# A change to a kernel

A Trainium2 kernel in raw Bass. Each change is traced through the code before it is run; then its result is given, and at the end why.

## The inputs

From the reference program:

~~~python
D_MODEL = 2048
BATCH = 1
SEQ = 256
DEPTH = 1
DIFF_V_DIM = 128
DIFF_QK_DIM = 64
DIFF_WIDTH = D_MODEL // 2
DIFF_HEADS = DIFF_WIDTH // DIFF_V_DIM
FOX_HEAD_DIM = 128
FOX_WIDTH = D_MODEL // 2
FOX_HEADS = FOX_WIDTH // FOX_HEAD_DIM
ROPE_THETA = 500000.0
ROPE_DIM = DIFF_QK_DIM // 4
BLOCK_Q = 128
EPS = 1e-6
SPLIT_SIZES = (
    DIFF_HEADS * 2 * DIFF_QK_DIM,
    DIFF_HEADS * 2 * DIFF_QK_DIM,
    DIFF_WIDTH,
    DIFF_WIDTH,
    FOX_WIDTH,
    FOX_WIDTH,
    FOX_WIDTH,
    FOX_WIDTH,
    FOX_HEADS,
    D_MODEL,
    D_MODEL,
)
N_IN = sum(SPLIT_SIZES)
kernel_name = "hybrid_diffattn_fox_gated_block"
_drawn_inputs = setup_inputs
def setup_inputs(seed: int = 0) -> dict:
    key = jax.random.key(seed)
    ks = jax.random.split(key, 14)
    f32 = jnp.float32
    x = jax.random.normal(ks[0], (BATCH, SEQ, D_MODEL), f32)
    g_norm = 1.0 + 0.02 * jax.random.normal(ks[1], (DEPTH, D_MODEL), f32)
    w_in = jax.random.normal(ks[2], (DEPTH, D_MODEL, N_IN), f32) * D_MODEL ** -0.5
    lambda_q1 = 0.1 * jax.random.normal(ks[3], (DEPTH, DIFF_QK_DIM), f32)
    lambda_k1 = 0.1 * jax.random.normal(ks[4], (DEPTH, DIFF_QK_DIM), f32)
    lambda_q2 = 0.1 * jax.random.normal(ks[5], (DEPTH, DIFF_QK_DIM), f32)
    lambda_k2 = 0.1 * jax.random.normal(ks[6], (DEPTH, DIFF_QK_DIM), f32)
    g_subln = 1.0 + 0.02 * jax.random.normal(ks[7], (DEPTH, DIFF_V_DIM), f32)
    b_forget = jax.random.uniform(ks[8], (DEPTH, FOX_HEADS), f32, minval=1.0, maxval=4.0)
    w_proj_a = jax.random.normal(ks[9], (DEPTH, DIFF_WIDTH, D_MODEL), f32) * DIFF_WIDTH ** -0.5
    w_proj_b = jax.random.normal(ks[10], (DEPTH, FOX_WIDTH, D_MODEL), f32) * FOX_WIDTH ** -0.5
    w_out = jax.random.normal(ks[11], (DEPTH, D_MODEL, D_MODEL), f32) * D_MODEL ** -0.5
    g_final = 1.0 + 0.02 * jax.random.normal(ks[12], (D_MODEL,), f32)
    return {"x": x, "g_norm": g_norm, "w_in": w_in,
            "lambda_q1": lambda_q1, "lambda_k1": lambda_k1,
            "lambda_q2": lambda_q2, "lambda_k2": lambda_k2,
            "g_subln": g_subln, "b_forget": b_forget,
            "w_proj_a": w_proj_a, "w_proj_b": w_proj_b, "w_out": w_out,
            "g_final": g_final}
def setup_inputs(seed=0):
    import zlib
    import numpy as np
    out = dict(_drawn_inputs(seed))
    spreads = {}
    factors = {'g_norm': 4.816,
     'lambda_q1': 8.0,
     'lambda_k1': 5.904,
     'lambda_q2': 8.0,
     'lambda_k2': 2.718,
     'g_subln': 8.0,
     'g_final': 2.903}
    for name, (base, spread) in spreads.items():
        noise = np.random.default_rng([zlib.crc32(name.encode()), seed]).standard_normal(out[name].shape)
        drawn = base * np.exp(spread * noise) if base else spread * noise
        out[name] = __import__('jax').numpy.asarray(drawn.astype(out[name].dtype))
    for name, factor in factors.items():
        out[name] = (out[name] * factor).astype(out[name].dtype)
    return out
~~~

## The kernel

This version passes the check below. Parts that the changes do not touch are left out, as marked.

~~~python
import math
import numpy as np
import concourse.bass as bass
from concourse import mybir
from contextlib import ExitStack
P = 128
D_MODEL = 2048
SEQ = 256
M_TILES = SEQ // P
KT = D_MODEL // P
HEADS = 8
HD = 128
QK = 64
WIDTH = 1024
ROPE_HALF = 8
EPS = 1e-6
NEG = -3.0e38
LAM_INIT = 0.8 - 0.6 * math.exp(-0.3 * 0)
CHUNK = 512
RING = 4
TILES = 8
SPLIT_AHEAD = 4
DIFF_COL = 0
FOX_COL = 4 * WIDTH
FL_COL = 8 * WIDTH
MERGE_COL = FL_COL + HEADS
Q_OFF, K_OFF, V_OFF, G_OFF = 0, WIDTH, 2 * WIDTH, 3 * WIDTH
C_ZERO, C_MASK, C_TRI, C_COS, C_SIN, C_SEL, C_ALL = 0, P, 2 * P, 3 * P, 3 * P + 16, 3 * P + 32, 3 * P + 40
def build(nc, x, g_norm, w_in, lq1, lk1, lq2, lk2, g_subln, b_forget, w_a, w_b, w_out, g_final,
# ... lines 30 to 32 left out
    ALU = mybir.AluOpType
    ACT = mybir.ActivationFunctionType
    AX = mybir.AxisListType
    ds = bass.ds
# ... lines 37 to 42 left out
    c_rows_dram = nc.dram_tensor("c_rows_dram", [HEADS, SEQ], fp32, kind="Internal").ap()
    ctx = ExitStack()
    with ctx:
        def sb(name, shape, dt=fp32):
            return ctx.enter_context(nc.sbuf_tensor(name, shape, dt))
        def bank(name):
            return ctx.enter_context(nc.psum_tensor(name, [P, 512], fp32))
        def sem(name):
            return ctx.enter_context(nc.semaphore(name))
# ... lines 52 to 54 left out
        hT_hi = sb("hT_hi", [P, KT, SEQ], fp32r)
        hT_lo = sb("hT_lo", [P, KT, SEQ], fp32r)
        fox_z = sb("fox_z", [P, M_TILES, 4 * WIDTH])
        diff_z = sb("diff_z", [P, M_TILES, 4 * WIDTH])
# ... lines 59 to 76 left out
        c_nat = sb("c_nat", [P, M_TILES, HEADS])
        c_neg = sb("c_neg", [HEADS, SEQ])
        qkv_nat = sb("qkv_nat", [P, M_TILES, 3, HD])
        qkT_hi = sb("qkT_hi", [P, 2, SEQ], fp32r)
        qkT_lo = sb("qkT_lo", [P, 2, SEQ], fp32r)
        v_hi = sb("v_hi", [P, M_TILES, HD], fp32r)
        v_lo = sb("v_lo", [P, M_TILES, HD], fp32r)
        bias = sb("bias", [P, 3 * P])
        probs = sb("probs", [P, 2, 3 * P])
        wait_slot = sb("wait_slot", [P, 1])
        row_max = sb("row_max", [P, 4])
        neg_max = sb("neg_max", [P, 4])
        sums = sb("sums", [P, 4])
        inv = sb("inv", [P, 4])
        pT_hi = sb("pT_hi", [P, 3 * P], fp32r)
        pT_lo = sb("pT_lo", [P, 3 * P], fp32r)
        gate_tanh = sb("gate_tanh", [P, M_TILES, HD])
        gate = sb("gate", [P, M_TILES, HD])
        og = sb("og", [P, M_TILES, HD])
        o_ssq = sb("o_ssq", [P, M_TILES])
        o_ms = sb("o_ms", [P, M_TILES])
        o_rstd = sb("o_rstd", [P, M_TILES])
# ... lines 99 to 106 left out
        ones = early[:, 4 * P:5 * P]
        gn_rows = early[0:KT, 5 * P:6 * P]
        flT = early[0:2 * HEADS, 6 * P:6 * P + SEQ]
        wfl_parts = qkT_hi[:].rearrange("p i n -> p (i n)")[:, 0:KT * 2 * HEADS + P - 2 * HEADS]
        wfl_v = wfl_parts[:, 0:KT * 2 * HEADS].rearrange("p (k c) -> p k c", c=2 * HEADS)
        mask = consts[:, C_MASK:C_MASK + P]
        zero_mask = consts[:, C_ZERO:C_ZERO + 2 * P]
# ... lines 114 to 124 left out
        Z = [bank(f"Z{i}") for i in range(4)]
        A, B, C, Dk = bank("A"), bank("B"), bank("C"), bank("Dk")
        T_BANKS = [A, B, C, Dk]
        SMALL = 16 * 7
        raw_loaded = [sem(f"raw_loaded{i}") for i in range(RING)]
        hi_ready, lo_ready, w_used = sem("hi_ready"), sem("lo_ready"), sem("w_used")
# ... lines 131 to 138 left out
        wfl_hi_ready, wfl_ready = sem("wfl_hi_ready"), sem("wfl_ready")
        flT_done, flT_ready = sem("flT_done"), sem("flT_ready")
# ... lines 141 to 144 left out
        act_step, dve_step, pool_step = sem("act_step"), sem("dve_step"), sem("pool_step")
        scale_ready, tanh_ready = sem("scale_ready"), sem("tanh_ready")
        qkv_ready, bias_ready = sem("qkv_ready"), sem("bias_ready")
        v_hi_ready, v_ready = sem("v_hi_ready"), sem("v_ready")
        qkT_done, qkT_hi_ready, qkT_ready = sem("qkT_done"), sem("qkT_hi_ready"), sem("qkT_ready")
        scores_done, max_ready, exp_done, probs_ready = sem("scores_done"), sem("max_ready"), sem("exp_done"), sem("probs_ready")
        pT_done, pT_hi_ready, pT_ready, o_done = sem("pT_done"), sem("pT_hi_ready"), sem("pT_ready"), sem("o_done")
        o_ms_ready = sem("o_ms_ready")
        o_squared, o_rstd_ready, og_ready = sem("o_squared"), sem("o_rstd_ready"), sem("og_ready")
        oT_done, oT_hi_ready, oT_lo_ready = sem("oT_done"), sem("oT_hi_ready"), sem("oT_lo_ready")
# ... lines 155 to 163 left out
            def load(c, j, src):
                if not (isinstance(c, int) and 8 * c + j < RING):
                    sp.wait_ge(lo_ready, 8 * c + (j - RING + 1))
                sp.dma_start(w_raw[:, j % RING], src).then_inc(raw_loaded[j % RING], 16)
# ... lines 168 to 195 left out
        def _(pe):
            def split_product(acc, a_hi, a_lo, b_hi, b_lo, first, last):
                pe.matmul(acc, a_hi, b_hi, start=first, stop=False)
                pe.matmul(acc, a_hi, b_lo, start=False, stop=False)
                return pe.matmul(acc, a_lo, b_hi, start=False, stop=last)
            def tile(c, j, pair, stat_hi, stat_lo, k0, first, last):
                pe.wait_ge(hi_ready, 8 * c + (j + 1))
                pe.wait_ge(lo_ready, 8 * c + (j + 1))
                for kk in range(2):
                    for m in range(M_TILES):
                        tok = slice(m * P, (m + 1) * P)
                        mm = split_product(Z[2 * pair + m][:], stat_hi[:, k0 + kk, tok], stat_lo[:, k0 + kk, tok],
                                           w_hi[:, j % RING, kk], w_lo[:, j % RING, kk], first and kk == 0, last and kk == 1)
                mm.then_inc(w_used, 1)
            def banks_free(fill):
                pe.wait_ge(evac[0], fill - 1)
                pe.wait_ge(evac[1], fill - 1)
            def z_tile(c, j, pair):
                tile(c, j, pair, hT_hi, hT_lo, 2 * j, j == 0, j == TILES - 1)
            def x_transposes(j):
                pe.wait_ge(x_loaded[j], 16)
                if j == 3:
                    pe.wait_ge(g_col_ready, 1)
                if j >= 4:
                    pe.wait_ge(xl_ready, j - 3)
                for kk in range(2):
                    for m in range(M_TILES):
                        k = 2 * j + kk
                        mm = pe.transpose(T_BANKS[j % 4][:, (2 * kk + m) * P:(2 * kk + m + 1) * P],
                                          x_sb[:, m, k * P:(k + 1) * P], ident[:])
                mm.then_inc(xT_done, 1)
            def head_transposes(g):
                pe.wait_ge(qkv_ready, g + 1)
                for i in range(2):
                    for m in range(M_TILES):
                        mm = pe.transpose(A[:, (2 * i + m) * P:(2 * i + m + 1) * P], qkv_nat[:, m, i, :], ident[:])
                mm.then_inc(qkT_done, 1)
            def scores(g, maps):
                pe.wait_ge(qkT_ready, g + 1)
                for i in range(maps):
                    part = slice(0, P) if maps == 1 else slice(i * QK, (i + 1) * QK)
                    for q, keys, cols in ((slice(0, P), slice(0, P), slice(0, P)),
                                          (slice(P, 2 * P), slice(0, 2 * P), slice(P, 3 * P))):
                        mm = split_product((B, C)[i][:, cols], qkT_hi[part, 0, q], qkT_lo[part, 0, q],
                                           qkT_hi[part, 1, keys], qkT_lo[part, 1, keys], True, True)
                mm.then_inc(scores_done, 1)
            def prob_transposes(ready, count):
                pe.wait_ge(ready, count)
                for b in range(3):
                    mm = pe.transpose(Dk[:, b * P:(b + 1) * P], probs[:, 0, b * P:(b + 1) * P], ident[:])
                mm.then_inc(pT_done, 1)
            def values(g):
                pe.wait_ge(v_ready, g + 1)
                pe.wait_ge(pT_ready, g + 1)
                for b, (q, k) in enumerate(((0, 0), (1, 0), (1, 1))):
                    cols = slice(b * P, (b + 1) * P)
                    mm = split_product(A[:, q * P:(q + 1) * P], pT_hi[:, cols], pT_lo[:, cols],
                                       v_hi[:, k, :], v_lo[:, k, :], b < 2, b != 1)
                mm.then_inc(o_done, 1)
            def gated_transposes(g):
                pe.wait_ge(og_ready, g + 1)
                for m in range(M_TILES):
                    mm = pe.transpose(Dk[:, m * P:(m + 1) * P], og[:, m, :], ident[:])
                mm.then_inc(oT_done, 1)
            def merged_transposes(n):
                pe.wait_ge(m_ready, n + 1)
                for i in range(4):
                    for m in range(M_TILES):
                        mm = pe.transpose((A, B)[i // 2][:, (2 * (i % 2) + m) * P:(2 * (i % 2) + m + 1) * P],
                                          m_a[:, m, i * P:(i + 1) * P], ident[:])
                mm.then_inc(mT_done, 1)
            pe.wait_ge(ident_ready, 2)
            pe.wait_ge(gn_loaded, 16)
            pe.matmul(Dk[:, 0:KT], gn_rows, ident[0:KT, 0:KT], start=True, stop=True).then_inc(gT_done, 1)
            x_transposes(0)
            x_transposes(1)
# ... lines 272 to 274 left out
                z_tile(0, j, 0)
                if j + 2 < TILES:
                    x_transposes(j + 2)
            pe.wait_ge(wfl_ready, 3)
            for k in range(KT):
                for n, part in enumerate((hT_hi, hT_lo)):
                    mm = pe.matmul(A[:, 0:SEQ], wfl_parts[:, 2 * HEADS * k:2 * HEADS * k + P], part[:, k, :],
                                   start=(k == 0 and n == 0), stop=(k == KT - 1 and n == 1))
            mm.then_inc(flT_done, 1)
            for j in range(TILES):
                z_tile(1, j, 1)
                if j == 0:
                    pe.wait_ge(flT_ready, 1)
                    pe.wait_ge(small_loaded, SMALL)
                    for m in range(M_TILES):
                        mm = pe.matmul(B[:, m * HEADS:(m + 1) * HEADS], flT[:, m * P:(m + 1) * P], sum_parts, start=True, stop=True)
                    mm.then_inc(fl_done, 1)
                if j == 2:
                    pe.wait_ge(log_f_ready, 1)
                    pe.wait_ge(pool_const, 2)
                    pe.matmul(B[:, 0:HEADS], tri, log_f[:, 0, :], start=True, stop=True)
                    pe.matmul(B[:, HEADS:2 * HEADS], ones, log_f[:, 0, :], start=True, stop=False)
                    pe.matmul(B[:, HEADS:2 * HEADS], tri, log_f[:, 1, :], start=False, stop=True).then_inc(c_done, 1)
                if j == 4:
                    pe.wait_ge(c_nat_ready, 1)
                    for m in range(M_TILES):
                        mm = pe.matmul(C[0:HEADS, m * P:(m + 1) * P], c_nat[:, m, :], ident[:], start=True, stop=True)
                    mm.then_inc(cT_done, 1)
            with pe.Fori(1, 4) as i:
                for half in range(2):
# ... lines 305 to 340 left out
            def projection(n):
                for j in range(TILES):
                    if j % 4 == 0:
                        banks_free(2 * n + (24 + j // 4))
                    if j < 4 and isinstance(n, int):
                        pe.wait_ge(oT_lo_ready, HEADS + 2 * j + 2)
                    tile(n + 24, j, j // 4, oT_hi, oT_lo, (HEADS if j < 4 else 0) + 2 * (j % 4), j % 4 == 0, j % 4 == 3)
                    if j == 1 and not isinstance(n, int):
                        merged_transposes(n - 1)
# ... lines 350 to 375 left out
        def _(act):
            def split(c, j):
                act.wait_ge(w_used, 8 * c + (j + 1))
                act.wait_ge(raw_loaded[j % RING], 32 * c + (16 * (2 + (j >= 4))))
                act.activation(w_hi[:, j % RING], w_raw[:, j % RING], ACT.Copy).then_inc(hi_ready, 1)
            def evacuate(c, half, z, col):
                act.wait_ge(w_used, 8 * c + 8)
                act.activation(z[:, 0, ds(col, CHUNK)], Z[2 * half][:], ACT.Copy, scale=rstd[:, 0:1]).then_inc(evac[0], 1)
            def x_part(j):
                act.wait_ge(xT_done, j + 1)
                for kk in range(2):
                    k = 2 * j + kk
                    ins = act.activation(hT_hi[:, k, :], T_BANKS[j % 4][:, kk * SEQ:(kk + 1) * SEQ], ACT.Copy,
                                         scale=g_col[:, k:k + 1])
                ins.then_inc(xh_ready, 1)
# ... lines 391 to 396 left out
            for j in range(TILES):
                if j < 4:
                    x_part(j + 4)
                if j in (4, 5):
                    m = j - 4
                    act.activation(square_out[:, m, :], x_sb[:, m, :], ACT.Square, accum_out=ssq[:, m:m + 1]).then_inc(x_squared, 1)
                if j == 6:
                    act.wait_ge(wfl_loaded, 16)
                    act.activation(wfl_v[:, :, 0:HEADS], wfl, ACT.Copy).then_inc(wfl_hi_ready, 1)
                split(0, j)
            act.wait_ge(rstd_ready, 1)
            evacuate(0, 0, fox_z, 0)
            for j in range(TILES):
                if j == 0:
                    act.wait_ge(fl_ready, 1)
                    act.activation(fl_abs[:], fl[:], ACT.Abs).then_inc(act_step, 1)
                    act.wait_ge(act_step, 1)
                    act.activation(fl_abs[:], fl_abs[:], ACT.Exp, scale=-1.0).then_inc(act_step, 1)
                    act.wait_ge(act_step, 2)
                    act.activation(fl_abs[:], fl_abs[:], ACT.Ln, bias=1.0).then_inc(softplus_ready, 1)
# ... lines 417 to 424 left out
                    for j in range(TILES):
                        split(c, j)
                    evacuate(c, half, fox_z, c * CHUNK)
            def qkT_hi_part(g, q_scale):
                act.wait_ge(qkT_done, g + 1)
                if q_scale is None:
                    act.activation(qkT_hi[:].rearrange("p i n -> p (i n)"), A[:], ACT.Copy).then_inc(qkT_hi_ready, 1)
                else:
                    act.activation(qkT_hi[:, 0, :], A[:, 0:SEQ], ACT.Copy, scale=q_scale)
                    act.activation(qkT_hi[:, 1, :], A[:, SEQ:2 * SEQ], ACT.Copy).then_inc(qkT_hi_ready, 1)
            def pT_hi_part(g):
                act.wait_ge(pT_done, g + 1)
                act.activation(pT_hi[:], Dk[:, 0:3 * P], ACT.Copy).then_inc(pT_hi_ready, 1)
            def tanh(z, h, n):
                act.wait_ge(evac[0], n)
                act.wait_ge(evac[1], n)
                act.activation(gate_tanh[:], z[:, :, ds(h * HD + G_OFF, HD)], ACT.Tanh, scale=0.5).then_inc(tanh_ready, 1)
            def exps(g, maps, scale):
                act.wait_ge(max_ready, g + 1)
                for i in range(maps):
                    act.activation(probs[:, i, 0:P], probs[:, i, 0:P], ACT.Exp, bias=neg_max[:, 2 * i:2 * i + 1],
                                   scale=scale, accum_out=sums[:, 2 * i:2 * i + 1])
                    ins = act.activation(probs[:, i, P:3 * P], probs[:, i, P:3 * P], ACT.Exp,
                                         bias=neg_max[:, 2 * i + 1:2 * i + 2], scale=scale,
                                         accum_out=sums[:, 2 * i + 1:2 * i + 2])
                ins.then_inc(exp_done, 1)
            def gated_hi(g, branch):
                act.wait_ge(oT_done, g + 1)
                act.activation(oT_hi[:, ds(g, 1), :], Dk[:, 0:SEQ].rearrange("p (a n) -> p a n", a=1), ACT.Copy,
                               scale=o_scale[:, branch:branch + 1]).then_inc(oT_hi_ready, 1)
            act.wait_ge(scale_ready, 2)
            with act.Fori(4, 8) as i:
                for half in range(2):
                    c = 2 * i + half
                    for j in range(TILES):
                        if j == 0:
                            qkT_hi_part(c - 8, HD ** -0.5)
                        if j == 4:
                            pT_hi_part(c - 8)
                        if j == 7:
                            gated_hi(c - 8, 0)
                        split(c, j)
# ... lines 467 to 471 left out
            with act.Fori(8, 12) as i:
                for half in range(2):
                    c = 2 * i + half
                    for j in range(TILES):
                        if j == 0:
                            qkT_hi_part(c - 8, None)
                        if j == 4:
                            pT_hi_part(c - 8)
                        if j == 5:
                            act.wait_ge(o_done, c - 7)
                            for m in range(M_TILES):
                                ins = act.activation(gate_tanh[:, m, :], A[:, m * P:(m + 1) * P], ACT.Square,
                                                     accum_out=o_ssq[:, m:m + 1])
                            ins.then_inc(o_squared, 1)
                        if j == 7:
                            gated_hi(c - 8, 1)
# ... lines 488 to 493 left out
            def merged_hi(n):
                act.wait_ge(mT_done, n + 1)
                for b in range(2):
                    act.activation(hT_hi[:, ds(4 * n + 2 * b, 2), :], (A, B)[b][:].rearrange("p (a n) -> p a n", a=2),
                                   ACT.Copy, scale=0.5).then_inc(mT_hi_ready, 1)
            def projection(n):
                for j in range(TILES):
                    if j < 2:
                        z = fox_z[:, :, ds(n * CHUNK + j * D_MODEL, CHUNK)]
                        act.activation(z, z, ACT.Tanh, scale=0.5).then_inc(merge_tanh, 1)
                    if j == 2 and not isinstance(n, int):
                        merged_hi(n - 1)
                    split(n + 24, j)
# ... lines 507 to 511 left out
            def square(m, n):
                act.wait_ge(evac[m], 33 + n)
                act.activation(fox_z[:, 1, m * D_MODEL + n * CHUNK:m * D_MODEL + (n + 1) * CHUNK], y_sb[:, m, n * CHUNK:(n + 1) * CHUNK],
                               ACT.Square, accum_out=y_ssq[:, m, n:n + 1]).then_inc(y_squared, 1)
# ... lines 516 to 538 left out
        def _(dve):
            step = [0]
            def chained(ins):
                step[0] += 1
                ins.then_inc(dve_step, 1)
                dve.wait_ge(dve_step, step[0])
            def split(c, j):
                dve.wait_ge(hi_ready, 8 * c + (j + 5))
                dve.tensor_tensor(w_lo[:, j % RING], w_raw[:, j % RING], w_hi[:, j % RING].bitcast(fp32),
                                  ALU.subtract).then_inc(lo_ready, 1)
            def evacuate(c, half, z, col):
                dve.wait_ge(w_used, 8 * c + 8)
                dve.tensor_scalar(z[:, 1, ds(col, CHUNK)], Z[2 * half + 1][:], rstd[:, 1:2], None,
                                  ALU.mult).then_inc(evac[1], 1)
            def x_part(j):
                dve.wait_ge(xh_ready, j + 1)
                for kk in range(2):
                    k = 2 * j + kk
                    ins = dve.scalar_tensor_tensor(hT_lo[:, k, :], T_BANKS[j % 4][:, kk * SEQ:(kk + 1) * SEQ],
                                                   g_col[:, k:k + 1], hT_hi[:, k, :].bitcast(fp32), ALU.mult, ALU.subtract)
                ins.then_inc(xl_ready, 1)
# ... lines 560 to 580 left out
            for j in range(TILES):
# ... lines 582 to 596 left out
                if j == 4:
                    dve.wait_ge(cT_done, 1)
                    dve.tensor_scalar(c_neg[:], C[0:HEADS, 0:SEQ], -1.0, None, ALU.mult).then_inc(c_neg_ready, 1)
                if j == 5:
                    for i in range(2):
                        dve.tensor_tensor_reduce(lam_tmp[:, i], lam_in[:, 2 * i, :], lam_in[:, 2 * i + 1, :], 1.0, 0.0,
                                                 ALU.mult, ALU.add, lam_dot[:, i:i + 1]).then_inc(lam_dots, 1)
                if j == 7:
                    dve.wait_ge(lam_exps, 1)
                    chained(dve.tensor_tensor(neg_lam[:], lam_exp[:, 1:2], lam_exp[:, 0:1], ALU.subtract))
                    dve.tensor_scalar(neg_lam[:], neg_lam[:], -LAM_INIT, None, ALU.add).then_inc(lam_ready, 1)
                    dve.tensor_scalar(o_scale[:, 1:2], o_scale[:, 1:2], 0.5 * (1.0 - LAM_INIT), None, ALU.mult).then_inc(scale_ready, 1)
                split(1, j)
            evacuate(1, 1, fox_z, CHUNK)
# ... lines 611 to 616 left out
            def masked_max(S, i, add0, add1):
                if i == 0:
                    dve.memset(wait_slot[:], 0.0)
                dve.tensor_tensor_reduce(probs[:, i, 0:P], S[:, 0:P], add0, 1.0, NEG, ALU.add, ALU.max,
                                         row_max[:, 2 * i:2 * i + 1]).then_inc(dve_step, 1)
                dve.tensor_tensor_reduce(probs[:, i, P:3 * P], S[:, P:3 * P], add1, 1.0, NEG, ALU.add, ALU.max,
                                         row_max[:, 2 * i + 1:2 * i + 2]).then_inc(dve_step, 1)
            def qkT_lo_part(g, q_scale):
                dve.wait_ge(qkT_hi_ready, g + 1)
                if q_scale is None:
                    dve.tensor_tensor(qkT_lo[:].rearrange("p i n -> p (i n)"), A[:],
                                      qkT_hi[:].rearrange("p i n -> p (i n)").bitcast(fp32), ALU.subtract).then_inc(qkT_ready, 1)
                else:
                    dve.scalar_tensor_tensor(qkT_lo[:, 0, :], A[:, 0:SEQ], q_scale, qkT_hi[:, 0, :].bitcast(fp32),
                                             ALU.mult, ALU.subtract)
                    dve.tensor_tensor(qkT_lo[:, 1, :], A[:, SEQ:2 * SEQ], qkT_hi[:, 1, :].bitcast(fp32),
                                      ALU.subtract).then_inc(qkT_ready, 1)
            def pT_lo_part(g):
                dve.wait_ge(pT_hi_ready, g + 1)
                dve.tensor_tensor(pT_lo[:], Dk[:, 0:3 * P], pT_hi[:].bitcast(fp32), ALU.subtract).then_inc(pT_ready, 1)
            def gate_product(z, h, g):
                dve.wait_ge(tanh_ready, g + 1)
                dve.scalar_tensor_tensor(gate[:], gate_tanh[:], 1.0, z[:, :, ds(h * HD + G_OFF, HD)],
                                         ALU.add, ALU.mult).then_inc(dve_step, 1)
            def gated_lo(g, branch):
                dve.wait_ge(oT_hi_ready, g + 1)
                dve.scalar_tensor_tensor(oT_lo[:, ds(g, 1), :], Dk[:, 0:SEQ].rearrange("p (a n) -> p a n", a=1),
                                         o_scale[:, branch:branch + 1], oT_hi[:, ds(g, 1), :].bitcast(fp32),
                                         ALU.mult, ALU.subtract).then_inc(oT_lo_ready, 1)
            s0 = step[0]
            with dve.Fori(4, 8) as i:
                for half in range(2):
                    c = 2 * i + half
                    steps = 3 * c + (s0 - 24)
                    for j in range(TILES):
                        if j == 0:
                            qkT_lo_part(c - 8, HD ** -0.5)
                        if j == 1:
                            dve.wait_ge(scores_done, c - 7)
                            dve.wait_ge(bias_ready, 2 * c - 14)
                            masked_max(B, 0, bias[:, 0:P], bias[:, P:3 * P])
                            dve.wait_ge(dve_step, steps + 2)
                            dve.tensor_scalar(neg_max[:, 0:2], row_max[:, 0:2], -1.0, None, ALU.mult).then_inc(max_ready, 1)
                        if j == 3:
                            dve.wait_ge(exp_done, c - 7)
                            dve.reciprocal(inv[:, 0:2], sums[:, 0:2])
                            gate_product(fox_z, c - 8, c - 8)
                        if j == 4:
                            pT_lo_part(c - 8)
                        if j == 5:
                            dve.wait_ge(o_done, c - 7)
                            dve.wait_ge(dve_step, steps + 3)
                            for m in range(M_TILES):
                                ins = dve.scalar_tensor_tensor(og[:, m, :], A[:, m * P:(m + 1) * P], inv[:, m:m + 1],
                                                               gate[:, m, :], ALU.mult, ALU.mult)
                            ins.then_inc(og_ready, 1)
                        if j == 7:
                            gated_lo(c - 8, 0)
# ... lines 675 to 677 left out
            with dve.Fori(8, 12) as i:
                for half in range(2):
                    c = 2 * i + half
                    steps = 9 * c + (s1 - 144)
                    for j in range(TILES):
                        if j == 0:
                            qkT_lo_part(c - 8, None)
                        if j == 1:
                            dve.wait_ge(scores_done, c - 7)
                            for mp, S in enumerate((B, C)):
                                masked_max(S, mp, mask, zero_mask)
                            dve.wait_ge(dve_step, steps + 4)
                            dve.tensor_scalar(neg_max[:], row_max[:], -(QK ** -0.5), None, ALU.mult).then_inc(max_ready, 1)
                        if j == 2:
                            dve.wait_ge(exp_done, c - 7)
                            dve.reciprocal(inv[:], sums[:]).then_inc(dve_step, 1)
                            dve.wait_ge(dve_step, steps + 5)
                            dve.tensor_scalar(inv[:, 2:4], inv[:, 2:4], neg_lam[:, 0:1], None, ALU.mult).then_inc(dve_step, 1)
                            dve.wait_ge(dve_step, steps + 6)
                            for m, sl in enumerate((slice(0, P), slice(P, 3 * P))):
                                dve.tensor_scalar(probs[:, 1, sl], probs[:, 1, sl], inv[:, 2 + m:3 + m], None,
                                                  ALU.mult).then_inc(dve_step, 1)
                            dve.wait_ge(dve_step, steps + 8)
                            for m, sl in enumerate((slice(0, P), slice(P, 3 * P))):
                                ins = dve.scalar_tensor_tensor(probs[:, 0, sl], probs[:, 0, sl], inv[:, m:m + 1],
                                                               probs[:, 1, sl], ALU.mult, ALU.add)
                            ins.then_inc(probs_ready, 1)
                        if j == 3:
                            gate_product(diff_z, c - 16, c - 8)
                        if j == 4:
                            pT_lo_part(c - 8)
                        if j == 5:
                            dve.wait_ge(o_squared, c - 15)
                            dve.tensor_scalar(o_ms[:], o_ssq[:], 1.0 / HD, EPS, ALU.mult, ALU.add).then_inc(o_ms_ready, 1)
                        if j == 6:
                            dve.wait_ge(o_rstd_ready, c - 15)
                            dve.wait_ge(dve_step, steps + 9)
                            for m in range(M_TILES):
                                ins = dve.scalar_tensor_tensor(og[:, m, :], A[:, m * P:(m + 1) * P], o_rstd[:, m:m + 1],
                                                               gate[:, m, :], ALU.mult, ALU.mult)
                            ins.then_inc(og_ready, 1)
                        if j == 7:
                            gated_lo(c - 8, 1)
                        split(c, j)
                    evacuate(c, half, fox_z, c * CHUNK - 16 * CHUNK)
            def merged_lo(n):
                for b in range(2):
                    dve.wait_ge(mT_hi_ready, 2 * n + (b + 1))
                    dve.scalar_tensor_tensor(hT_lo[:, ds(4 * n + 2 * b, 2), :], (A, B)[b][:].rearrange("p (a n) -> p a n", a=2),
                                             0.5, hT_hi[:, ds(4 * n + 2 * b, 2), :].bitcast(fp32),
                                             ALU.mult, ALU.subtract).then_inc(mT_lo_ready, 1)
            def gate_branch(n, branch, dst):
                dve.wait_ge(w_used, 8 * n + (8 * 24 + 4 + 4 * branch))
                dve.wait_ge(merge_tanh, 2 * n + (1 + branch))
                for m in range(M_TILES):
                    dve.scalar_tensor_tensor(dst[:, m, :], fox_z[:, m, ds(n * CHUNK + branch * D_MODEL, CHUNK)], 1.0,
                                             Z[2 * branch + m][:], ALU.add, ALU.mult).then_inc(evac[m], 1)
            def projection(n):
                for j in range(TILES):
                    if j == 2 and not isinstance(n, int):
                        merged_lo(n - 1)
                    split(n + 24, j)
                    if j == 3:
                        gate_branch(n, 0, m_a)
                gate_branch(n, 1, m_b)
                dve.wait_ge(evac[1], 2 * n + 26)
                dve.tensor_tensor(m_a, m_a, m_b, ALU.add).then_inc(m_ready, 1)
# ... lines 745 to 748 left out
            def residual(m, n):
                sl = slice(n * CHUNK, (n + 1) * CHUNK)
                dve.tensor_tensor(y_sb[:, m, sl], Z[2 * (n % 2) + m][:], x_sb[:, m, sl], ALU.add).then_inc(evac[m], 1)
# ... lines 752 to 771 left out
            for m in range(M_TILES):
# ... lines 773 to 781 left out
                dve.scalar_tensor_tensor(yg[:, m, 3 * CHUNK:], y_sb[:, m, 3 * CHUNK:], rstd[:, m:m + 1], rows[:, 3 * CHUNK:],
                                         ALU.mult, ALU.mult).then_inc(out_ready[1], 1)
        @block.gpsimd
        def _(pool):
            step = [0]
            def chained(ins):
                step[0] += 1
                ins.then_inc(pool_step, 1)
                pool.wait_ge(pool_step, step[0])
            pool.memset(ident[:], 0.0).then_inc(ident_ready, 1)
# ... lines 792 to 807 left out
            pool.wait_ge(c_stored, 16)
            pool.dma_start(rows[:], c_rows_dram.rearrange("(a h) n -> a (h n)", a=1).to_broadcast([P, HEADS * SEQ])).then_inc(rows_loaded, 16)
            def past(c):
                pool.wait_ge(w_used, 8 * c - 2)
            def head_copy(z, h, g=None):
                if g is not None:
                    pool.wait_ge(v_ready, g)
                src = z[:, :, 0:3 * WIDTH].rearrange("p m (i n) -> p m i n", i=3)[:, :, :, ds(h * HD, HD)]
                pool.tensor_copy(qkv_nat[:], src).then_inc(qkv_ready, 1)
            def head_v(z, h, g, c=None):
                if c is not None:
                    pool.wait_ge(w_used, 8 * c - 1)
                pool.tensor_copy(v_hi[:], z[:, :, ds(h * HD + V_OFF, HD)]).then_inc(v_hi_ready, 1)
                pool.wait_ge(qkv_ready, g + 1)
                pool.wait_ge(v_hi_ready, g + 1)
                pool.tensor_tensor(v_lo[:], qkv_nat[:, :, 2, :], v_hi[:].bitcast(fp32), ALU.subtract).then_inc(v_ready, 1)
            def head_bias(h, steps):
                for m, sl in enumerate((slice(0, P), slice(P, 3 * P))):
                    n = (m + 1) * P
                    pool.tensor_tensor(bias[:, sl], rows[:].rearrange("p (h n) -> p h n", h=HEADS)[:, ds(h, 1), 0:n],
                                       c_nat[:, m, ds(h, 1)].unsqueeze(2).to_broadcast([P, 1, n]),
                                       ALU.add).then_inc(pool_step, 1)
                pool.wait_ge(pool_step, steps)
                for sl in (slice(0, P), slice(2 * P, 3 * P)):
                    pool.tensor_tensor(bias[:, sl], bias[:, sl], mask, ALU.add).then_inc(bias_ready, 1)
            def evacuated(n):
                pool.wait_ge(evac[0], n)
                pool.wait_ge(evac[1], n)
            evacuated(6)
            pool.wait_ge(rows_loaded, 16)
            pool.wait_ge(c_nat_ready, 1)
            head_copy(fox_z, 0)
            head_bias(0, step[0] + 2)
            head_v(fox_z, 0, 0)
            with pool.Fori(9, 16) as c:
                past(c)
                head_copy(fox_z, c - 8, c - 8)
                head_bias(c - 8, 2 * c + (step[0] + 2 - 16))
                head_v(fox_z, c - 8, c - 8, c)
            step[0] += 2 * HEADS
            evacuated(12)
            for m in range(M_TILES):
# ... lines 850 to 857 left out
                chained(pool.tensor_tensor(x2, rope_t[:, 2], rope_t[:, 3], ALU.add))
            evacuated(14)
            past(16)
            head_copy(diff_z, 0, 8)
            head_v(diff_z, 0, 8, 16)
            def head_rstd(c):
                pool.wait_ge(o_ms_ready, c - 15)
                pool.tensor_tensor(o_rstd[:], o_ms[:], neg_half[:], ALU.pow).then_inc(o_rstd_ready, 1)
            with pool.Fori(16, 23) as c:
                head_rstd(c)
                past(c + 1)
                head_copy(diff_z, c - 15, c - 7)
                head_v(diff_z, c - 15, c - 7, c + 1)
            head_rstd(23)
            pool.wait_ge(gf_loaded, 16)
            for n in range(3):
                sl = slice(n * CHUNK, (n + 1) * CHUNK)
                for m in range(M_TILES):
                    pool.wait_ge(evac[m], 33 + n)
                    pool.tensor_tensor(yg[:, m, sl], y_sb[:, m, sl], rows[:, sl], ALU.mult).then_inc(yg_ready, 1)
            for m in range(M_TILES):
                pool.wait_ge(y_ms_ready, 3 + m)
                pool.tensor_tensor(rstd[:, m:m + 1], ms[:, m:m + 1], neg_half[:, m:m + 1], ALU.pow).then_inc(y_rstd_ready, 1)
def kernel(x, g_norm, w_in, lambda_q1, lambda_k1, lambda_q2, lambda_k2, g_subln, b_forget,
# ... lines 882 to 891 left out
    consts[0:2 * HEADS, C_SEL:C_SEL + HEADS] = np.tile(np.eye(HEADS), (2, 1))
# ... lines 893 to 899 left out
    for name, value in named.items():
        a = np.ascontiguousarray(value)
        arrays[f"in_{name}"] = a
        args.append(nc.dram_tensor(f"in_{name}", a.shape, mybir.dt.from_np(a.dtype), kind="ExternalInput").ap())
    args.append(nc.dram_tensor("out_y", (1, SEQ, D_MODEL), mybir.dt.float32, kind="ExternalOutput").ap())
# ... lines 905 to 908 left out
~~~

## The check

Each version is built for the chip and then run in the instruction-level simulator with its race detector on. The run must end, and the outputs must be finite and agree with the reference within bounds. A version can fail by a data race, a semaphore race, a deadlock, NaN or inf, wrong values, a read of memory that it has not written, or a refusal by the build. The simulator fills memory that was never written with NaN and refuses most reads of bytes that still belong to an earlier tile.

## Change 1, to the kernel above

~~~diff
--- before.py
+++ after.py
@@ -77,10 +77,7 @@
         c_nat = sb("c_nat", [P, M_TILES, HEADS])
         c_neg = sb("c_neg", [HEADS, SEQ])
         qkv_nat = sb("qkv_nat", [P, M_TILES, 3, HD])
-        qkT_hi = sb("qkT_hi", [P, 2, SEQ], fp32r)
-        qkT_lo = sb("qkT_lo", [P, 2, SEQ], fp32r)
-        v_hi = sb("v_hi", [P, M_TILES, HD], fp32r)
-        v_lo = sb("v_lo", [P, M_TILES, HD], fp32r)
+        qkT = sb("qkT", [P, 2, SEQ])
         bias = sb("bias", [P, 3 * P])
         probs = sb("probs", [P, 2, 3 * P])
         wait_slot = sb("wait_slot", [P, 1])
@@ -88,10 +85,11 @@
         neg_max = sb("neg_max", [P, 4])
         sums = sb("sums", [P, 4])
         inv = sb("inv", [P, 4])
-        pT_hi = sb("pT_hi", [P, 3 * P], fp32r)
-        pT_lo = sb("pT_lo", [P, 3 * P], fp32r)
+        pT = sb("pT", [P, 3 * P])
+        wfl_parts = sb("wfl_parts", [P, KT * 2 * HEADS + P - 2 * HEADS], fp32r)
         gate_tanh = sb("gate_tanh", [P, M_TILES, HD])
         gate = sb("gate", [P, M_TILES, HD])
+        o_square = sb("o_square", [P, M_TILES, HD])
         og = sb("og", [P, M_TILES, HD])
         o_ssq = sb("o_ssq", [P, M_TILES])
         o_ms = sb("o_ms", [P, M_TILES])
@@ -107,7 +105,6 @@
         ones = early[:, 4 * P:5 * P]
         gn_rows = early[0:KT, 5 * P:6 * P]
         flT = early[0:2 * HEADS, 6 * P:6 * P + SEQ]
-        wfl_parts = qkT_hi[:].rearrange("p i n -> p (i n)")[:, 0:KT * 2 * HEADS + P - 2 * HEADS]
         wfl_v = wfl_parts[:, 0:KT * 2 * HEADS].rearrange("p (k c) -> p k c", c=2 * HEADS)
         mask = consts[:, C_MASK:C_MASK + P]
         zero_mask = consts[:, C_ZERO:C_ZERO + 2 * P]
@@ -145,10 +142,9 @@
         act_step, dve_step, pool_step = sem("act_step"), sem("dve_step"), sem("pool_step")
         scale_ready, tanh_ready = sem("scale_ready"), sem("tanh_ready")
         qkv_ready, bias_ready = sem("qkv_ready"), sem("bias_ready")
-        v_hi_ready, v_ready = sem("v_hi_ready"), sem("v_ready")
-        qkT_done, qkT_hi_ready, qkT_ready = sem("qkT_done"), sem("qkT_hi_ready"), sem("qkT_ready")
+        qkT_done, qkT_ready = sem("qkT_done"), sem("qkT_ready")
         scores_done, max_ready, exp_done, probs_ready = sem("scores_done"), sem("max_ready"), sem("exp_done"), sem("probs_ready")
-        pT_done, pT_hi_ready, pT_ready, o_done = sem("pT_done"), sem("pT_hi_ready"), sem("pT_ready"), sem("o_done")
+        pT_done, pT_ready, o_done = sem("pT_done"), sem("pT_ready"), sem("o_done")
         o_ms_ready = sem("o_ms_ready")
         o_squared, o_rstd_ready, og_ready = sem("o_squared"), sem("o_rstd_ready"), sem("og_ready")
         oT_done, oT_hi_ready, oT_lo_ready = sem("oT_done"), sem("oT_hi_ready"), sem("oT_lo_ready")
@@ -236,8 +232,7 @@
                     part = slice(0, P) if maps == 1 else slice(i * QK, (i + 1) * QK)
                     for q, keys, cols in ((slice(0, P), slice(0, P), slice(0, P)),
                                           (slice(P, 2 * P), slice(0, 2 * P), slice(P, 3 * P))):
-                        mm = split_product((B, C)[i][:, cols], qkT_hi[part, 0, q], qkT_lo[part, 0, q],
-                                           qkT_hi[part, 1, keys], qkT_lo[part, 1, keys], True, True)
+                        mm = pe.matmul((B, C)[i][:, cols], qkT[part, 0, q], qkT[part, 1, keys], start=True, stop=True)
                 mm.then_inc(scores_done, 1)
             def prob_transposes(ready, count):
                 pe.wait_ge(ready, count)
@@ -245,12 +240,10 @@
                     mm = pe.transpose(Dk[:, b * P:(b + 1) * P], probs[:, 0, b * P:(b + 1) * P], ident[:])
                 mm.then_inc(pT_done, 1)
             def values(g):
-                pe.wait_ge(v_ready, g + 1)
                 pe.wait_ge(pT_ready, g + 1)
                 for b, (q, k) in enumerate(((0, 0), (1, 0), (1, 1))):
-                    cols = slice(b * P, (b + 1) * P)
-                    mm = split_product(A[:, q * P:(q + 1) * P], pT_hi[:, cols], pT_lo[:, cols],
-                                       v_hi[:, k, :], v_lo[:, k, :], b < 2, b != 1)
+                    mm = pe.matmul(A[:, q * P:(q + 1) * P], pT[:, b * P:(b + 1) * P], qkv_nat[:, k, 2, :],
+                                   start=b < 2, stop=b != 1)
                 mm.then_inc(o_done, 1)
             def gated_transposes(g):
                 pe.wait_ge(og_ready, g + 1)
@@ -275,27 +268,28 @@
                 z_tile(0, j, 0)
                 if j + 2 < TILES:
                     x_transposes(j + 2)
-            pe.wait_ge(wfl_ready, 3)
-            for k in range(KT):
-                for n, part in enumerate((hT_hi, hT_lo)):
-                    mm = pe.matmul(A[:, 0:SEQ], wfl_parts[:, 2 * HEADS * k:2 * HEADS * k + P], part[:, k, :],
-                                   start=(k == 0 and n == 0), stop=(k == KT - 1 and n == 1))
-            mm.then_inc(flT_done, 1)
             for j in range(TILES):
                 z_tile(1, j, 1)
                 if j == 0:
+                    pe.wait_ge(wfl_ready, 3)
+                    for k in range(KT):
+                        for n, part in enumerate((hT_hi, hT_lo)):
+                            mm = pe.matmul(A[:, 0:SEQ], wfl_parts[:, 2 * HEADS * k:2 * HEADS * k + P], part[:, k, :],
+                                           start=(k == 0 and n == 0), stop=(k == KT - 1 and n == 1))
+                    mm.then_inc(flT_done, 1)
+                if j == 1:
                     pe.wait_ge(flT_ready, 1)
                     pe.wait_ge(small_loaded, SMALL)
                     for m in range(M_TILES):
                         mm = pe.matmul(B[:, m * HEADS:(m + 1) * HEADS], flT[:, m * P:(m + 1) * P], sum_parts, start=True, stop=True)
                     mm.then_inc(fl_done, 1)
-                if j == 2:
+                if j == 3:
                     pe.wait_ge(log_f_ready, 1)
                     pe.wait_ge(pool_const, 2)
                     pe.matmul(B[:, 0:HEADS], tri, log_f[:, 0, :], start=True, stop=True)
                     pe.matmul(B[:, HEADS:2 * HEADS], ones, log_f[:, 0, :], start=True, stop=False)
                     pe.matmul(B[:, HEADS:2 * HEADS], tri, log_f[:, 1, :], start=False, stop=True).then_inc(c_done, 1)
-                if j == 4:
+                if j == 5:
                     pe.wait_ge(c_nat_ready, 1)
                     for m in range(M_TILES):
                         mm = pe.matmul(C[0:HEADS, m * P:(m + 1) * P], c_nat[:, m, :], ident[:], start=True, stop=True)
@@ -425,16 +419,16 @@
                     for j in range(TILES):
                         split(c, j)
                     evacuate(c, half, fox_z, c * CHUNK)
-            def qkT_hi_part(g, q_scale):
+            def head_qkT(g, q_scale):
                 act.wait_ge(qkT_done, g + 1)
                 if q_scale is None:
-                    act.activation(qkT_hi[:].rearrange("p i n -> p (i n)"), A[:], ACT.Copy).then_inc(qkT_hi_ready, 1)
+                    act.activation(qkT[:].rearrange("p i n -> p (i n)"), A[:], ACT.Copy).then_inc(qkT_ready, 1)
                 else:
-                    act.activation(qkT_hi[:, 0, :], A[:, 0:SEQ], ACT.Copy, scale=q_scale)
-                    act.activation(qkT_hi[:, 1, :], A[:, SEQ:2 * SEQ], ACT.Copy).then_inc(qkT_hi_ready, 1)
-            def pT_hi_part(g):
+                    act.activation(qkT[:, 0, :], A[:, 0:SEQ], ACT.Copy, scale=q_scale)
+                    act.activation(qkT[:, 1, :], A[:, SEQ:2 * SEQ], ACT.Copy).then_inc(qkT_ready, 1)
+            def head_pT(g):
                 act.wait_ge(pT_done, g + 1)
-                act.activation(pT_hi[:], Dk[:, 0:3 * P], ACT.Copy).then_inc(pT_hi_ready, 1)
+                act.activation(pT[:], Dk[:, 0:3 * P], ACT.Copy).then_inc(pT_ready, 1)
             def tanh(z, h, n):
                 act.wait_ge(evac[0], n)
                 act.wait_ge(evac[1], n)
@@ -458,9 +452,9 @@
                     c = 2 * i + half
                     for j in range(TILES):
                         if j == 0:
-                            qkT_hi_part(c - 8, HD ** -0.5)
+                            head_qkT(c - 8, HD ** -0.5)
                         if j == 4:
-                            pT_hi_part(c - 8)
+                            head_pT(c - 8)
                         if j == 7:
                             gated_hi(c - 8, 0)
                         split(c, j)
@@ -474,13 +468,13 @@
                     c = 2 * i + half
                     for j in range(TILES):
                         if j == 0:
-                            qkT_hi_part(c - 8, None)
+                            head_qkT(c - 8, None)
                         if j == 4:
-                            pT_hi_part(c - 8)
+                            head_pT(c - 8)
                         if j == 5:
                             act.wait_ge(o_done, c - 7)
                             for m in range(M_TILES):
-                                ins = act.activation(gate_tanh[:, m, :], A[:, m * P:(m + 1) * P], ACT.Square,
+                                ins = act.activation(o_square[:, m, :], A[:, m * P:(m + 1) * P], ACT.Square,
                                                      accum_out=o_ssq[:, m:m + 1])
                             ins.then_inc(o_squared, 1)
                         if j == 7:
@@ -621,19 +615,6 @@
                                          row_max[:, 2 * i:2 * i + 1]).then_inc(dve_step, 1)
                 dve.tensor_tensor_reduce(probs[:, i, P:3 * P], S[:, P:3 * P], add1, 1.0, NEG, ALU.add, ALU.max,
                                          row_max[:, 2 * i + 1:2 * i + 2]).then_inc(dve_step, 1)
-            def qkT_lo_part(g, q_scale):
-                dve.wait_ge(qkT_hi_ready, g + 1)
-                if q_scale is None:
-                    dve.tensor_tensor(qkT_lo[:].rearrange("p i n -> p (i n)"), A[:],
-                                      qkT_hi[:].rearrange("p i n -> p (i n)").bitcast(fp32), ALU.subtract).then_inc(qkT_ready, 1)
-                else:
-                    dve.scalar_tensor_tensor(qkT_lo[:, 0, :], A[:, 0:SEQ], q_scale, qkT_hi[:, 0, :].bitcast(fp32),
-                                             ALU.mult, ALU.subtract)
-                    dve.tensor_tensor(qkT_lo[:, 1, :], A[:, SEQ:2 * SEQ], qkT_hi[:, 1, :].bitcast(fp32),
-                                      ALU.subtract).then_inc(qkT_ready, 1)
-            def pT_lo_part(g):
-                dve.wait_ge(pT_hi_ready, g + 1)
-                dve.tensor_tensor(pT_lo[:], Dk[:, 0:3 * P], pT_hi[:].bitcast(fp32), ALU.subtract).then_inc(pT_ready, 1)
             def gate_product(z, h, g):
                 dve.wait_ge(tanh_ready, g + 1)
                 dve.scalar_tensor_tensor(gate[:], gate_tanh[:], 1.0, z[:, :, ds(h * HD + G_OFF, HD)],
@@ -649,8 +630,6 @@
                     c = 2 * i + half
                     steps = 3 * c + (s0 - 24)
                     for j in range(TILES):
-                        if j == 0:
-                            qkT_lo_part(c - 8, HD ** -0.5)
                         if j == 1:
                             dve.wait_ge(scores_done, c - 7)
                             dve.wait_ge(bias_ready, 2 * c - 14)
@@ -661,8 +640,6 @@
                             dve.wait_ge(exp_done, c - 7)
                             dve.reciprocal(inv[:, 0:2], sums[:, 0:2])
                             gate_product(fox_z, c - 8, c - 8)
-                        if j == 4:
-                            pT_lo_part(c - 8)
                         if j == 5:
                             dve.wait_ge(o_done, c - 7)
                             dve.wait_ge(dve_step, steps + 3)
@@ -680,8 +657,6 @@
                     c = 2 * i + half
                     steps = 9 * c + (s1 - 144)
                     for j in range(TILES):
-                        if j == 0:
-                            qkT_lo_part(c - 8, None)
                         if j == 1:
                             dve.wait_ge(scores_done, c - 7)
                             for mp, S in enumerate((B, C)):
@@ -704,8 +679,6 @@
                             ins.then_inc(probs_ready, 1)
                         if j == 3:
                             gate_product(diff_z, c - 16, c - 8)
-                        if j == 4:
-                            pT_lo_part(c - 8)
                         if j == 5:
                             dve.wait_ge(o_squared, c - 15)
                             dve.tensor_scalar(o_ms[:], o_ssq[:], 1.0 / HD, EPS, ALU.mult, ALU.add).then_inc(o_ms_ready, 1)
@@ -808,19 +781,10 @@
             pool.wait_ge(c_stored, 16)
             pool.dma_start(rows[:], c_rows_dram.rearrange("(a h) n -> a (h n)", a=1).to_broadcast([P, HEADS * SEQ])).then_inc(rows_loaded, 16)
             def past(c):
-                pool.wait_ge(w_used, 8 * c - 2)
-            def head_copy(z, h, g=None):
-                if g is not None:
-                    pool.wait_ge(v_ready, g)
+                pool.wait_ge(w_used, 8 * c - 1)
+            def head_copy(z, h):
                 src = z[:, :, 0:3 * WIDTH].rearrange("p m (i n) -> p m i n", i=3)[:, :, :, ds(h * HD, HD)]
                 pool.tensor_copy(qkv_nat[:], src).then_inc(qkv_ready, 1)
-            def head_v(z, h, g, c=None):
-                if c is not None:
-                    pool.wait_ge(w_used, 8 * c - 1)
-                pool.tensor_copy(v_hi[:], z[:, :, ds(h * HD + V_OFF, HD)]).then_inc(v_hi_ready, 1)
-                pool.wait_ge(qkv_ready, g + 1)
-                pool.wait_ge(v_hi_ready, g + 1)
-                pool.tensor_tensor(v_lo[:], qkv_nat[:, :, 2, :], v_hi[:].bitcast(fp32), ALU.subtract).then_inc(v_ready, 1)
             def head_bias(h, steps):
                 for m, sl in enumerate((slice(0, P), slice(P, 3 * P))):
                     n = (m + 1) * P
@@ -838,12 +802,10 @@
             pool.wait_ge(c_nat_ready, 1)
             head_copy(fox_z, 0)
             head_bias(0, step[0] + 2)
-            head_v(fox_z, 0, 0)
             with pool.Fori(9, 16) as c:
                 past(c)
-                head_copy(fox_z, c - 8, c - 8)
+                head_copy(fox_z, c - 8)
                 head_bias(c - 8, 2 * c + (step[0] + 2 - 16))
-                head_v(fox_z, c - 8, c - 8, c)
             step[0] += 2 * HEADS
             evacuated(12)
             for m in range(M_TILES):
@@ -858,16 +820,14 @@
                 chained(pool.tensor_tensor(x2, rope_t[:, 2], rope_t[:, 3], ALU.add))
             evacuated(14)
             past(16)
-            head_copy(diff_z, 0, 8)
-            head_v(diff_z, 0, 8, 16)
+            head_copy(diff_z, 0)
             def head_rstd(c):
                 pool.wait_ge(o_ms_ready, c - 15)
                 pool.tensor_tensor(o_rstd[:], o_ms[:], neg_half[:], ALU.pow).then_inc(o_rstd_ready, 1)
             with pool.Fori(16, 23) as c:
                 head_rstd(c)
                 past(c + 1)
-                head_copy(diff_z, c - 15, c - 7)
-                head_v(diff_z, c - 15, c - 7, c + 1)
+                head_copy(diff_z, c - 15)
             head_rstd(23)
             pool.wait_ge(gf_loaded, 16)
             for n in range(3):
~~~

### Trace

1. Hunks in order, without judgement.
- Declarations: `qkT_hi/lo`, `v_hi/lo`, `pT_hi/lo` go. `qkT`, `pT` (fp32), a separate `wfl_parts` (fp32r) and `o_square` arrive.
- The `wfl_parts` alias line is removed.
- Semaphores `v_hi_ready`, `v_ready`, `qkT_hi_ready`, `pT_hi_ready` go.
- `scores`: one fp32 matmul into B/C. `values`: one fp32 matmul into A per block, reading `qkv_nat[:, k, 2, :]`, without the `v_ready` wait.
- PE, chunk 1: the forget-gate product moves after tile 0. The later steps move from j = 0, 2, 4 to 1, 3, 5.
- ACT: `head_qkT` and `head_pT` now raise `qkT_ready` and `pT_ready`. Square writes `o_square`.
- DVE: both lo parts are removed with their waits.
- Pool: `past` is now `8c - 1`, and `head_v` is removed.

2. Space per partition. Removed: 2×2048 + 2×1024 + 2×1536 = 9216 bytes. Added: 2048 + 1536 + 368×4 + 1024 = 6080. The total shrinks.

3. Are the new operands legal? Stationary `qkT[part, 0, q]` and moving `qkT[part, 1, keys]` share partition ranges, 0:128 or 64-row halves. Widths are 128 and 256 columns, and outputs are fp32 in one bank. `pT` and `qkv_nat[:, k, 2, :]` are both fp32 with 128 rows. No fp32 operand meets an fp32r one.

4. Who writes `wfl_parts` before its read? ACT writes the hi columns through `wfl_v`. The other writers behind `wfl_ready` 3 are left out. Last slice: k = 15, columns 240:368, exactly the tensor's width. The name is unchanged, so writers using `wfl_parts` or `wfl_v` reach the new bytes.

5. Accumulation in A. Block b=0 starts and stops columns 0:128. Block b=1 starts columns 128:256, and b=2 adds there. The Trainium skill's PSUM page says a first matmul clears the whole bank's bits; columns 0:128 receive no further addition, so nothing is lost.

6. Can the moved chunk-1 steps deadlock? `split(c, j)` supplies tile j+4: DVE waits for `hi_ready` at `8 * c + (j + 5)`. Tiles (1,0) to (1,3) therefore come from chunk-0 splits 4 to 7. ACT waits for `fl_ready` before `split(1, 0)`; PE needs only tiles 0 and 1 to reach `fl_done`. `c_done` needs tile 3, also supplied from chunk 0. `cT_done` comes after tile 5, which needs `split(1, 1)`; DVE waits for `cT_done` at j=4, after that split. Where DVE waits for `flT_done` and `c_done` is left out, as are SP's calls of `load`. The PE waits on `log_f_ready` and `c_nat_ready` occur later than before, which is easier to satisfy. A in the product was last used by `x_transposes(4)`, whose readers `x_transposes(7)` did not cover by itself (`xl_ready` 4); the wait before `z_tile(0, j)` is left out, but the product reads all of `hT_lo`, so that ordering was needed for the same product before and it only moves later.

7. Does Pool overwrite V while `values` reads it? Head g+1 has c = g+9, so `past` waits for `w_used` ≥ 8(g+8)+7, the end of tile 6 of chunk g+8. The old `head_v` used exactly `8 * c - 1` before overwriting `v_hi`, the operand `values(g)` read. First trip: c=9 waits for 71, protecting head 0. Middle: c=12 waits for 95, protecting head 3. Diff head 0: `past(16)` is 127. Last: c=22 gives `past(23)` = 183, protecting the preceding head. Each threshold equals the old V threshold. PE matmuls complete in program order, as the TensorE page states. The placement of `values` is left out, but it is the same instruction position the old bound guarded.

8. Could the later `past` starve PE? It would only if `head_transposes(g+1)` preceded tile 6. It writes A, read by the og product of g. In the diff loop that product is after `split(c, 5)`, hence after tile 5; `head_qkT` comes at ACT's next chunk. A position between tiles 5 and 6 is not excluded by the printed lines, and nothing shown places it there. This remains a residual risk.

9. `bias` reuse. DVE reads it at j=1 before `split(c, 1)`, which feeds tile 5. The old threshold meant tile 5 finished; 8c-1 is stronger.

10. `qkv_ready` counts: 1 + 7 + 1 + 7 = 16, and each `head_transposes(g)` waits for g+1. `values(g)` follows it on PE, so V is written: one copy fills all three slots.

11. Did the removed DVE lo parts order anything? Formerly `o_done` followed `pT_ready` from DVE, hence `gate_product`. Now `pT_ready` comes from ACT, so Square at j=5 could have overwritten `gate_tanh` while DVE read it. Square now writes `o_square`, closing that. The next `tanh` follows `gated_hi`, whose `oT_done` descends from `og_ready`, after `gate_product`.

12. `neg_max`, `probs` and `sums` across heads: DVE waits for `scores_done` of g+1, which descends from ACT's `qkT_ready`, issued after ACT's exponentials of g. PE's earlier reads of `probs` also complete before. Exponentials of g+1 follow `max_ready`, raised by DVE after its reciprocal. These are closed.

13. `qkT` reuse: ACT writes head g+1 after `qkT_done`, later on PE than `scores(g)`. `pT` reuse: `pT_done` of g+1 is later on PE than `values(g)`. Bank A: `values` follows `scores`, which waited for `qkT_ready`, so ACT's copy has ended. Bank Dk: `gated_transposes` follows `values`, which waited for `pT_ready`. `gated_lo(g)` on DVE precedes its `max_ready` for g+1, so the next probability transposes are ordered.

14. Values: full fp32 replaces the three-term split, with the query scale still applied and the mask unchanged. No loss is expected.

15. Weighing: no fault follows from printed lines. The riskiest new access is PE's read of `qkv_nat[:, k, 2, :]` against Pool's next copy, closed by `pool.wait_ge(w_used, 8 * c - 1)`. Unseen PE and SP placement leaves some deadlock risk. The forecast is a pass.

Verdict before the run: it passes the check (chance of passing: 84 in 100).

### Result

The version passed the check.

## Why change 1 passed

A near version failed with a data race:

~~~text
PsumBankConflict: PSUM bank conflict (core 0): Activation READ(A) and the earlier DVE READ(A) both use PSUM bank 4, partitions 0-31, and nothing orders them: the earlier instruction is DVE instruction #111 and engine Activation is only synchronized with DVE instructions through #106.
Prior Instruction I-3487 : DVE TensorCopy wait:S[qkT_done]>=R[DVE_tmp_3484] out=[dt.float32@qkT_set+256:[[512, 128], [1, 256]]] in=[dt.float32@A_set+256:[[512, 128], [1, 256]]]  update:S[kT_ready]++1
[cut]
~~~

From that version to this one (the hunks that bear on the fault; 3 others are left out):

~~~diff
--- before.py
+++ after.py
@@ -227,6 +228,5 @@
                 mm.then_inc(qkT_done, 1)
             def scores(g, maps):
-                pe.wait_ge(qT_ready, g + 1)
-                pe.wait_ge(kT_ready, g + 1)
+                pe.wait_ge(qkT_ready, g + 1)
                 for i in range(maps):
                     part = slice(0, P) if maps == 1 else slice(i * QK, (i + 1) * QK)
@@ -420,7 +420,11 @@
                         split(c, j)
                     evacuate(c, half, fox_z, c * CHUNK)
-            def head_qT(g, q_scale):
+            def head_qkT(g, q_scale):
                 act.wait_ge(qkT_done, g + 1)
-                act.activation(qkT[:, 0, :], A[:, 0:SEQ], ACT.Copy, scale=q_scale).then_inc(qT_ready, 1)
+                if q_scale is None:
+                    act.activation(qkT[:].rearrange("p i n -> p (i n)"), A[:], ACT.Copy).then_inc(qkT_ready, 1)
+                else:
+                    act.activation(qkT[:, 0, :], A[:, 0:SEQ], ACT.Copy, scale=q_scale)
+                    act.activation(qkT[:, 1, :], A[:, SEQ:2 * SEQ], ACT.Copy).then_inc(qkT_ready, 1)
             def head_pT(g):
                 act.wait_ge(pT_done, g + 1)
@@ -449,5 +453,5 @@
                     for j in range(TILES):
                         if j == 0:
-                            head_qT(c - 8, HD ** -0.5)
+                            head_qkT(c - 8, HD ** -0.5)
                         if j == 4:
                             head_pT(c - 8)
@@ -465,5 +469,5 @@
                     for j in range(TILES):
                         if j == 0:
-                            head_qT(c - 8, 1.0)
+                            head_qkT(c - 8, None)
                         if j == 4:
                             head_pT(c - 8)
@@ -612,7 +616,4 @@
                 dve.tensor_tensor_reduce(probs[:, i, P:3 * P], S[:, P:3 * P], add1, 1.0, NEG, ALU.add, ALU.max,
                                          row_max[:, 2 * i + 1:2 * i + 2]).then_inc(dve_step, 1)
-            def head_kT(g):
-                dve.wait_ge(qkT_done, g + 1)
-                dve.tensor_copy(qkT[:, 1, :], A[:, SEQ:2 * SEQ]).then_inc(kT_ready, 1)
             def gate_product(z, h, g):
                 dve.wait_ge(tanh_ready, g + 1)
@@ -630,6 +631,4 @@
                     steps = 3 * c + (s0 - 24)
                     for j in range(TILES):
-                        if j == 0:
-                            head_kT(c - 8)
                         if j == 1:
                             dve.wait_ge(scores_done, c - 7)
@@ -659,6 +658,4 @@
                     steps = 9 * c + (s1 - 144)
                     for j in range(TILES):
-                        if j == 0:
-                            head_kT(c - 8)
                         if j == 1:
                             dve.wait_ge(scores_done, c - 7)
~~~

The weakest place is bank A just after `head_transposes`. In the passing version ACT alone evacuates it: `head_qkT` waits for `qkT_done`, copies the q and k halves, and the last copy raises `qkT_ready`. PE waits for that in `scores`. DVE has no reader there.

In the near version `head_qT` on ACT and `head_kT` on DVE both waited only for `qkT_done` and read different columns of A. The message names the DVE TensorCopy with `update:S[kT_ready]` and an Activation READ(A), with ACT synchronized with DVE only through #106, before #111. The Activation side is not printed in full; it is likely `head_qT` of the same head, because the `Square` read follows `o_done`, which descends from `kT_ready` through `scores`.

The rule comes from the message and the Trainium skill's PSUM page: two engines on one bank and quadrant must be ordered, even for two reads of disjoint columns.

The kernel before change 1 also read A from both engines, but `dve.wait_ge(qkT_hi_ready, g + 1)` put DVE's read after ACT's. Change 1 removes that wait together with the DVE reader, so nothing is left to order at this point.

On a chip. No chip run of this version is shown, and a pass in the simulator leaves that open.

The trace in hindsight. The forecast was right. Step 13 comes closest to the deciding point: `scores` "waited for `qkT_ready`, so ACT's copy has ended". It never asks whether a second engine reads A alongside that copy, which is what broke the near version.

Step 11 is sound: ACT now raises `pT_ready`, so `Square` is no longer ordered after `gate_product`, and writing `o_square` avoids that race on `gate_tanh`. Step 7's 71, 95, 127 and 183 recount correctly.

Steps 6, 7, 8 and 11 lean on left-out lines: SP's calls of `load` and DVE waits, the PE positions of `values` and `head_transposes`, and the place of `tanh`. The simulator pass settles the deadlock doubts of steps 6 and 8 for the simulator.

To carry over. When a change moves or splits a PSUM evacuation between ACT and DVE, list every engine reading that bank after the same matmul semaphore. Require a wait between any two of them on one bank and quadrant, even for reads of disjoint columns.
